# A change to a kernel

A Trainium2 kernel in raw Bass. Each change is traced through the code before it is run; then its result is given, and at the end why.

## The inputs

From the reference program:

~~~python
D_MODEL = 2048
BATCH = 1
SEQ = 256
DEPTH = 1
GLA_HEADS = 4
GLA_HEAD_K = D_MODEL // (2 * GLA_HEADS)
GLA_HEAD_V = D_MODEL // GLA_HEADS
GLA_GATE_RANK = 16
GLA_GATE_NORMALIZER = 16.0
GLA_CHUNK = 64
GLA_QK_W = GLA_HEADS * GLA_HEAD_K
GLA_V_W = GLA_HEADS * GLA_HEAD_V
DSA_HEADS = 16
DSA_HEAD_DIM = D_MODEL // DSA_HEADS
DSA_LATENT = 256
DSA_TOPK = 256
DSA_Q_BLOCK = 128
IDX_HEADS = 16
IDX_DIM = 64
DSA_Q_W = DSA_HEADS * DSA_LATENT
REL_BUCKETS = 32
REL_MAX_DIST = 128
D_FF = 4 * D_MODEL
N_MOD = 6
EPS = 1e-6
IN_SIZES = (GLA_QK_W, GLA_QK_W, GLA_V_W, GLA_GATE_RANK, GLA_V_W,
            DSA_Q_W, DSA_LATENT, IDX_HEADS * IDX_DIM, IDX_DIM, IDX_HEADS,
            D_MODEL, D_MODEL)
N_IN = sum(IN_SIZES)
kernel_name = "hybrid_gla_dsa_gated_parallel"
_drawn_inputs = setup_inputs
def setup_inputs(seed: int = 0) -> dict:
    key = jax.random.key(seed)
    ks = jax.random.split(key, 17)
    f32 = jnp.float32
    D = D_MODEL
    nrm = lambda k, shape, s: jax.random.normal(k, shape, f32) * s
    return {
        "x": nrm(ks[0], (BATCH, SEQ, D), 1.0),
        "c": nrm(ks[1], (BATCH, D), 1.0),
        "w_mod": nrm(ks[2], (DEPTH, D, N_MOD * D), 0.5 * D ** -0.5),
        "b_mod": nrm(ks[3], (DEPTH, N_MOD * D), 0.02),
        "norm1_g": 1.0 + nrm(ks[4], (DEPTH, D), 0.02),
        "w_in": nrm(ks[5], (DEPTH, D, N_IN), D ** -0.5),
        "w_gate_up": nrm(ks[6], (DEPTH, GLA_GATE_RANK, GLA_QK_W), GLA_GATE_RANK ** -0.5),
        "b_gate": nrm(ks[7], (DEPTH, GLA_QK_W), 0.1),
        "gla_norm_g": 1.0 + nrm(ks[8], (DEPTH, GLA_HEAD_V), 0.02),
        "kv_norm_g": 1.0 + nrm(ks[9], (DEPTH, DSA_LATENT), 0.02),
        "w_uv": nrm(ks[10], (DEPTH, DSA_HEADS, DSA_LATENT, DSA_HEAD_DIM), DSA_LATENT ** -0.5),
        "w_out": nrm(ks[11], (DEPTH, D, D), D ** -0.5),
        "norm2_g": 1.0 + nrm(ks[12], (DEPTH, D), 0.02),
        "w_ff1": nrm(ks[13], (DEPTH, D, D_FF), D ** -0.5),
        "w_ff2": nrm(ks[14], (DEPTH, D_FF, D), D_FF ** -0.5),
        "rel_bias": nrm(ks[15], (REL_BUCKETS, DSA_HEADS), 0.5),
        "final_g": 1.0 + nrm(ks[16], (D,), 0.02),
    }
def setup_inputs(seed=0):
    import zlib
    import numpy as np
    out = dict(_drawn_inputs(seed))
    spreads = {}
    factors = {'norm1_g': 8.0,
     'b_gate': 8.0,
     'gla_norm_g': 21.529,
     'kv_norm_g': 46.727,
     'norm2_g': 18.574,
     'rel_bias': 18.617,
     'final_g': 24.891}
    for name, (base, spread) in spreads.items():
        noise = np.random.default_rng([zlib.crc32(name.encode()), seed]).standard_normal(out[name].shape)
        drawn = base * np.exp(spread * noise) if base else spread * noise
        out[name] = __import__('jax').numpy.asarray(drawn.astype(out[name].dtype))
    for name, factor in factors.items():
        out[name] = (out[name] * factor).astype(out[name].dtype)
    return out
~~~

## The kernel

This version passes the check below. Parts that the changes do not touch are left out, as marked.

~~~python
from contextlib import ExitStack
import numpy as np
import concourse.bass as bass
from concourse import mybir
F32 = mybir.dt.float32
F32R = mybir.dt.float32r
U8 = mybir.dt.uint8
ACT = mybir.ActivationFunctionType
ALU = mybir.AluOpType
AX_X = mybir.AxisListType.X
P = 128
D = 2048
S = 256
T = S // P
KT = D // P
W = 512
PIECES = 8
PK = KT // PIECES
# ... lines 19 to 22 left out
H_DSA, LAT, HD = 16, 256, 128
# ... lines 24 to 29 left out
MW = 512
MODS = N_MOD * D // MW
MOD_FIRST = 2 * D // MW
GROUPS = D // W
# ... lines 34 to 44 left out
C_IQ, C_Q, C_K, C_V, C_QL, C_RG, C_GD, C_WO, C_FF = 1, 3, 5, 7, 11, 19, 27, 31, 35
CHUNKS = C_FF + 32
MOD_FROM = 2
JOINT = 0
MOD_ORDER = [n // 2 + (D // MW if n % 2 == 0 else 0) for n in range(MOD_FIRST)]
LEVELS = [1, 2, 4, 8, 16, 32, 64]
PLAN = [(2, 14, 1), (16, 2, 2), (20, 2, 4), (28, 8, 1), (36, 8, 3), (60, 7, 1)]
def group_slot(c):
    return (c - C_FF) % 8
def pa_uses(c):
    sums = int(mod_ends(c))
    if c == 0:
        return GROUPS
    if c == 2:
        return 3
    if 3 <= c <= 11:
        return 1 + sums
    if 12 <= c <= 15:
        return 3 + sums
    if 16 <= c <= 19:
        return 2 + sums
    if 20 <= c <= 27:
        return sums
    if is_gt_stage(c):
        return 1 + sums
    if C_WO < c < C_FF:
        return sums
    if c == C_FF:
        return GROUPS // 2
    if c > C_FF:
        return 1 if 1 <= group_slot(c) <= 4 else 0
    return 0
def pb_uses(c):
    if c == 0:
        return MOD_FIRST
    if c == C_FF:
        return GROUPS // 2
# ... lines 82 to 87 left out
    if c == 8:
        return 2
    if 9 <= c <= 11:
# ... lines 91 to 101 stand in the diff
    return C_GD + 1 <= c <= C_WO
def prefix(f, start=0):
    out = [start]
    for c in range(CHUNKS + 8):
        out.append(out[-1] + f(c))
    return out
SETUP_PA = 1
SETUP_PB = 1
PA_AT, PB_AT = prefix(pa_uses, SETUP_PA), prefix(pb_uses, SETUP_PB)
MOD_AT = prefix(lambda c: mod_ops(c) // PK, MOD_FIRST * PIECES)
FF1_AT = prefix(lambda c: int(c > C_FF and 1 <= group_slot(c) <= 4))
class Pos:
    def __init__(self, first, i=0, stride=0):
        self.first, self.i, self.stride = first, i, stride
        self.n = self.at(range(CHUNKS + 16))
    def at(self, table):
        per = table[self.first + self.stride] - table[self.first]
        return table[self.first] + self.i * per if per else table[self.first]
def run_plan(eng, chunk):
    for first, body, times in PLAN:
# ... lines 122 to 145 left out
def build_layer(nc, x, c, w_mod, b_mod, norm1_g, w_in, w_gate_up, b_gate, gla_norm_g, kv_norm_g,
# ... lines 147 to 162 left out
    with ExitStack() as ctx:
        def sem(name):
            return ctx.enter_context(nc.semaphore(name))
        base = (nc.sbuf_base + 63) // 64 * 64
        KIB = 1024
        at = [base]
# ... lines 169 to 190 left out
        m_sum = place("m_sum", [P, 2, MW])
        r_att = region(6)
        m_sum_b = place("m_sum_b", [P, 2, MW], F32, r_att)
# ... lines 194 to 210 left out
        bias = place("bias", [P, H_DSA, S], F32, r_act + 16 * KIB)
        gate_x = place("gate_x", [P, 8, S], F32, r_act + 16 * KIB)
        gate_e = place("gate_e", [P, 8, S], F32, r_act + 24 * KIB)
# ... lines 214 to 236 left out
        gate1_row = place("gate1_row", [P, D], F32, r_g)
        gate2_row = place("gate2_row", [P, D], F32, r_g + 8 * KIB)
# ... lines 239 to 241 left out
        ones = place("ones", [P, P])
# ... lines 243 to 250 left out
        c_act = place("c_act", [P, KT])
        c_tmp = place("c_tmp", [P, 3, KT])
        iw = place("iw", [P, T, H_IDX])
        st = place("st", [P, 64])
# ... lines 255 to 260 left out
        root, eps = st[:, 28:28 + T], st[:, 36:37]
        ssq_parts = st[:, 40:40 + T * GROUPS].rearrange("p (t j) -> p t j", t=T)
        acc = ctx.enter_context(nc.psum_tensor("acc", [P, 2, T, W], F32))
        pa = ctx.enter_context(nc.psum_tensor("pa", [P, 2, W], F32))
        pb = ctx.enter_context(nc.psum_tensor("pb", [P, 2, W], F32))
        raw_landed = [sem(f"raw_landed{n}") for n in range(RING)]
        hi_ready = sem("hi_ready")
        lo_ready = sem("lo_ready")
        pe_used = sem("pe_used")
        pa_full, pa_read = sem("pa_full"), sem("pa_read")
        pb_full, pb_read = sem("pb_full"), sem("pb_read")
        z_full = sem("z_full")
# ... lines 273 to 278 stand in the diff
        normed_ready = [sem(f"normed_ready{t}") for t in range(T)]
        h_full_ready = sem("h_full_ready")
        x_ssq, root_ready = sem("x_ssq"), sem("root_ready")
        scale_ready = sem("scale_ready")
        h_hi_ready, h_lo_ready = sem("h_hi_ready"), sem("h_lo_ready")
        rows_stored, bias_landed = sem("rows_stored"), sem("bias_landed")
        kv_ssq, misc_ready, kv_chain = sem("kv_ssq"), sem("misc_ready"), sem("kv_chain")
        gate_chain, gate_l_ready = sem("gate_chain"), sem("gate_l_ready")
        decay_ready = sem("decay_ready")
        score_zero, score_steps = sem("score_zero"), sem("score_steps")
        score_masked, topk_steps, mask_ready = sem("score_masked"), sem("topk_steps"), sem("mask_ready")
        wuv_landed = sem("wuv_landed")
        v_ready = sem("v_ready")
        level_diff, level_exp, level_ready = sem("level_diff"), sem("level_exp"), sem("level_ready")
        att_zero = sem("att_zero")
        dsa_steps, prob_ready, inv_ready = sem("dsa_steps"), sem("prob_ready"), sem("inv_ready")
        o_ssq, o_steps = sem("o_ssq"), sem("o_steps")
        gate_steps, merge_steps = sem("gate_steps"), sem("merge_steps")
        split_hi = sem("split_hi")
        diag_ready = sem("diag_ready")
        final_row_landed = sem("final_row_landed")
        x_again = sem("x_again")
        res_steps = sem("res_steps")
        norm_steps = sem("norm_steps")
        square_ready = sem("square_ready")
        out_ready, out_stored = sem("out_ready"), sem("out_stored")
        def raw_count(pos, p):
# ... lines 306 to 311 stand in the diff
            if p + AHEAD < PIECES:
                return pos, p + AHEAD
            return Pos(pos.first + 1, pos.i, pos.stride), p + AHEAD - PIECES
        def width(pos, p=0):
            return MISC if pos.first == JOINT and p % RING < 2 else W
        def h_psum(k, g):
            if k == 0:
                return pa, pa_full, pa_read, PA_AT[0] + g
            if g % 2 == 0:
                return pa, pa_full, pa_read, PA_AT[C_FF] + g // 2
            return pb, pb_full, pb_read, PB_AT[C_FF] + g // 2
        block = ctx.enter_context(nc.Block())
        @block.sync
        def _(sp):
            sp.dma_start(c_act[:, :], c_v).then_inc(c_landed, 16)
            def load_first_mod(n):
                m = MOD_ORDER[n]
                for q in range(PIECES):
                    if n * PIECES + q >= RING:
                        sp.wait_ge(mod_done, (n * PIECES + q - RING + 1) * PK)
                    sp.dma_start(m_raw[:, q % RING, :, :],
                                 w_mod_v[:, q * PK:(q + 1) * PK, m * MW:(m + 1) * MW]).then_inc(
                                     mod_landed[q % RING], 16)
            def load(n, p, view, col, row=0):
                sp.wait_ge(lo_ready, PIECES * n + p - RING + 1)
                k = row + p * PK
                sp.dma_start(w_raw[:, p % RING, :, :], view[:, bass.ds(k, PK), bass.ds(col, W)]).then_inc(
# ... lines 339 to 371 left out
            with sp.Fori(0, FF // D) as g:
                for j in range(D // W):
                    for p in range(PIECES):
                        load(g * 8 + (C_FF + j), p, w_ff1_v, g * D + j * W)
                for j in range(D // W):
                    for p in range(PIECES):
                        load(g * 8 + (C_FF + 4 + j), p, w_ff2_v, j * W, g * KT)
            for j in range(GROUPS):
                cols = slice(j * W, (j + 1) * W)
                sp.wait_ge(out_ready, j + 1)
                sp.dma_start(out_v[:, :, cols], normed[:, :, cols]).then_inc(out_stored, 16)
            sp.wait_ge(out_stored, 16 * GROUPS)
# ... lines 384 to 390 stand in the diff
                [H_DSA, P, KEYS])).then_inc(rows_stored, 16)
            def load_mod(n, q, col):
                pool.wait_ge(mod_done, n * PK + (1 - RING) * PK)
                pool.dma_start(m_raw[:, q % RING, :, :],
                               w_mod_v[:, q * PK:(q + 1) * PK, bass.ds(col, MW)]).then_inc(mod_late[q % RING], 16)
            def load_mods(start, stop):
                for n in range(start, stop):
                    load_mod(n, n % PIECES, n // PIECES * MW)
            def mod_piece(c):
                return MOD_FIRST * PIECES + (c - MOD_FROM) * PIECES // 2
# ... lines 401 to 418 left out
            pool.wait_ge(pa_full, PA_AT[12])
            pool.wait_ge(pb_full, PB_AT[12])
            for half in range(2):
                src = bass.AP(tensor=bias_rows_h, offset=P - 1 + half * 8 * P * KEYS,
                              ap=[[KEYS - 1, P], [P * KEYS, 8], [1, S]])
                pool.dma_start(bias[:, 8 * half:8 * half + 8, :], src).then_inc(bias_landed, 16)
# ... lines 425 to 431 left out
            load_mods(mod_piece(C_WO + 1), MODS * PIECES)
            pool.wait_ge(pb_full, PB_AT[35])
# ... lines 434 to 436 left out
        def _(act):
            def high(pos, p):
                s = p % RING
                act.wait_ge(raw_landed[s], raw_count(pos, p))
                if not (pos.first == JOINT and p < RING):
# ... lines 442 to 447 stand in the diff
                (onehot[:, :], onehot_d), (table[:, :], rel_bias),
                (vec_rows[0:mod_rows, :], b_mod.rearrange("l (a p) -> (l a) p", p=P)),
# ... lines 450 to 452 left out
                (gate_up[:, :], w_gate_up.rearrange("l r n -> (l r) n")),
                (kv_g[:, :], kv_norm_g.to_broadcast([P, LAT])),
# ... lines 455 to 462 stand in the diff
            def part_squares(j):
                cols = slice(j * W, (j + 1) * W)
# ... lines 465 to 467 left out
            def normalise(k):
                take_root(ssq_x, D, norm_steps, NORM_STEPS * k + 1)
                act.wait_ge(norm_steps, NORM_STEPS * (k + 1))
                for g in range(GROUPS):
                    cols = slice(g * W, (g + 1) * W)
                    nc.scalar.activation(normed[:, 1, cols], xs[:, 1, cols], ACT.Copy,
                                         scale=rin_x[:, 1:2]).then_inc(normed_ready[1], 1)
                    if k and g % 2:
                        h_high(k, g // 2)
            def h_high(k, g):
                ps, fulls, frees, use = h_psum(k, g)
                act.wait_ge(fulls, use + 1)
                act.wait_ge(scale_ready, k * GROUPS + g + 1)
                if k or g:
                    act.wait_ge(h_lo_ready, k * GROUPS + g)
# ... lines 483 to 488 left out
                act.wait_ge(h_full_ready, 3 * (k * GROUPS + g + 1))
# ... lines 490 to 492 left out
            def take(pos, func, to=None):
                prev = pos.n - 1
                act.wait_ge(pe_used, PIECES * prev + PIECES)
                if pos.first == C_FF + 1:
                    act.wait_ge(h_lo_ready, 2 * GROUPS)
# ... lines 498 to 510 left out
            def chunk(pos):
                c = pos.first
                for p in range(PIECES):
# ... lines 514 to 521 left out
                    if p == 0 and c == C_FF:
                        part_squares_of(3, 1)
                        normalise(1)
                    at_, q = later(pos, p)
                    if at_.first < CHUNKS:
                        high(at_, q)
                    if c == C_FF and p in (1, 3):
# ... lines 529 to 534 stand in the diff
                            for t in range(T):
                                nc.scalar.activation(junk[:, t, 0:LAT], z[:, t, 0:LAT], ACT.Square,
                                                     accum_out=ssq_kv[:, t:t + 1]).then_inc(kv_ssq, 1)
                            take_root(ssq_kv, LAT, kv_ssq, T)
                        if p == 2:
                            act.wait_ge(pa_full, PA_AT[2] + 1)
                            nc.scalar.activation(kvt[:, :, :].rearrange("p a s -> p (a s)"), pa[:, 0, :], ACT.Copy)
                            nc.scalar.activation(ikt[:, :], pa[:, 1, 0:S], ACT.Copy)
                            nc.scalar.activation(a_t[:, :], pa[0:RANK, 1, S:2 * S], ACT.Copy).then_inc(pa_read, 1)
                        if p == 3:
# ... lines 545 to 562 stand in the diff
                        to = (iqt, qt, kt)[(c - 2) // 2][:, half:half + 4, :]
                        if c == 6:
                            act.wait_ge(score_steps, 4 * H_IDX // 2)
                        ins = copy_pa(to, DK ** -0.5 if c in (4, 5) else 1.0)
                        ins.then_inc(pa_read, 1)
                    if c in (3, 4) and 3 <= p <= 6:
                        k = 4 * (c - 3) + p - 3
                        act.wait_ge(pb_full, PB_AT[3] + k + 1)
                        if k:
                            act.wait_ge(score_steps, 4 * k)
                        ins = nc.scalar.activation(relu[:, :, :], pb[:, :, 0:KEYS], ACT.Relu)
                        ins.then_inc(pb_read, 1)
                    if c in (5, 6) and p in (3, 5):
                        k = 2 * (c - 5) + (p - 3) // 2
                        act.wait_ge(pb_full, PB_AT[5] + k + 1)
                        act.wait_ge(rows_stored, 16)
                        ins = nc.scalar.activation(vals[:, :, k * W:(k + 1) * W], pb[:, :, :], ACT.Copy)
                        ins.then_inc(pb_read, 1)
                    if 8 <= c <= 11 and p in (1, 2):
                        k = 2 * (c - 8) + p - 1
                        act.wait_ge(level_diff, k + 1)
                        nc.scalar.activation(level[k % 2][:, :, :], level[k % 2][:, :, :], ACT.Exp,
                                             scale=1.0 / 16.0).then_inc(level_exp, 1)
                    if 12 <= c <= 19:
                        u = pos.n - 12
                        if p == 1:
                            act.wait_ge(pa_full, pos.at(PA_AT) + 1)
                            ins = copy_pa(q_lat[:, :, :])
                            ins.then_inc(pa_read, 1)
                        if p == 3 and c <= 15:
                            act.wait_ge(pa_full, pos.at(PA_AT) + 2)
# ... lines 594 to 597 left out
                        if p == 4:
                            act.wait_ge(dsa_steps, u * DSA_STEPS + DSA_STEPS)
                            for e in range(2):
                                for t, (a, b) in enumerate(((0, P), (P, KEYS))):
                                    n = 2 * e + t
                                    nc.scalar.activation(logit[:, e, a:b], logit[:, e, a:b], ACT.Exp,
                                                         bias=neg_top[:, 2 * t + e:2 * t + e + 1],
                                                         accum_out=total[:, n:n + 1]).then_inc(prob_ready, 1)
                        last = 2 if c > 15 else 3
                        if p == 6:
                            act.wait_ge(pa_full, pos.at(PA_AT) + last)
                            ins = nc.scalar.activation(prob_t[:, :, :], pa[:, :, 0:KEYS], ACT.Copy)
                            ins.then_inc(pa_read, 1)
                        if p == 7:
                            act.wait_ge(pb_full, pos.at(PB_AT) + 2)
                            act.wait_ge(inv_ready, u + 1)
                            for e in range(2):
                                for t in range(T):
                                    n = 2 * e + t
                                    ins = nc.scalar.activation(y_dsa[:, t, bass.ds((u * 2 + e) * HD, HD)],
# ... lines 618 to 633 stand in the diff
            def part_squares_of(j, k):
                act.wait_ge(res_steps, 2 * (j + 1) + (2 * 16 - 2 * 4) * (k - 1) + (2 * 4 if k > 1 else 0))
                part_squares(j)
            act.wait_ge(x_landed, 16 * T)
            act.wait_ge(ones_ready, 1)
            for j in range(GROUPS):
                part_squares(j)
            normalise(0)
            for g in range(GROUPS):
                for s in range(RING):
                    high(Pos(JOINT), g * RING + s)
                h_high(0, g)
            high(Pos(2), 0)
            high(Pos(2), 1)
            act.wait_ge(pe_used, 2 * PIECES - 2)
            act.wait_ge(h_lo_ready, GROUPS)
            nc.scalar.activation(z[:, :, 0:MISC], acc[:, 0, :, 0:MISC], ACT.Copy).then_inc(z_full, 1)
# ... lines 651 to 655 left out
        def _(dve):
# ... lines 657 to 662 left out
            def mod_add(count, j, sums=m_sum):
                q = j % PIECES
                r = q % RING
                if j < MOD_FIRST * PIECES:
                    dve.wait_ge(mod_landed[r], 16 * (j // RING + 1))
                else:
                    dve.wait_ge(mod_late[r], count * (16 // RING) + (16 - (MOD_FIRST * PIECES + r) * (16 // RING)))
                for a in range(PK):
                    k = q * PK + a
                    s, b = m_raw[:, r, a, :], sums[:, a, :]
                    if q == 0:
                        ins = nc.vector.tensor_scalar(b, s, c_act[:, k:k + 1], None, ALU.mult)
                    else:
# ... lines 676 to 681 stand in the diff
                                              vec_cols[:, bass.ds(m * MB, MB)], ALU.add)
                ins.then_inc(free, 1)
            def inverse_root(of, to, n, count, step, start):
                mean, y, a = st[:, 30:30 + T], st[:, 32:32 + T], st[:, 34:34 + T]
                nc.vector.tensor_scalar(mean, of, 1.0 / n, EPS, ALU.mult, ALU.add).then_inc(step, 1)
                dve.wait_ge(root_ready, count)
# ... lines 688 to 693 left out
                nc.vector.scalar_tensor_tensor(to, a, 1.5, y, ALU.add, ALU.mult).then_inc(step, 1)
            def norm_root(k):
                dve.wait_ge(x_ssq, T * GROUPS * (k + 1))
                nc.vector.tensor_reduce(ssq_x, ssq_parts, AX_X, ALU.add).then_inc(norm_steps, 1)
                dve.wait_ge(norm_steps, NORM_STEPS * k + 1)
                inverse_root(ssq_x, rin_x, D, ROOT_X[k], norm_steps, NORM_STEPS * k + 1)
                dve.wait_ge(norm_steps, NORM_STEPS * (k + 1))
            def normalise(k, g):
                cols = slice(g * W, (g + 1) * W)
                nc.vector.tensor_scalar(normed[:, 0, cols], xs[:, 0, cols], rin_x[:, 0:1], None,
                                        ALU.mult).then_inc(normed_ready[0], 1)
            def h_low(k, g):
                dve.wait_ge(h_hi_ready, k * GROUPS + g + 1)
                nc.vector.tensor_tensor(h_lo[:, 4 * g:4 * g + 4, :].rearrange("p a s -> p (a s)"),
                                        full[:, :, :].rearrange("p a s -> p (a s)"),
                                        h_hi[:, 4 * g:4 * g + 4, :].rearrange("p a s -> p (a s)").bitcast(F32),
                                        ALU.subtract).then_inc(h_lo_ready, 1)
# ... lines 711 to 747 left out
            def chunk(pos):
                c = pos.first
                for p in range(PIECES):
# ... lines 751 to 768 left out
                    if c == 3 and p == 3:
                        dve.wait_ge(gate_l_ready, 1)
                        nc.vector.scalar_tensor_tensor(gate_x[:, :, :], gate_x[:, :, :], 0.0, gate_e[:, :, :],
                                                       ALU.min, ALU.subtract).then_inc(gate_chain, 1)
                    if c == 3 and p == 7:
                        dve.wait_ge(gate_chain, 3)
# ... lines 775 to 780 left out
                    if c in (3, 4) and 3 <= p <= 6:
                        k = 4 * (c - 3) + p - 3
                        dve.wait_ge(pb_read, PB_AT[3] + k + 1)
                        for e in range(2):
                            for t, (a, b) in enumerate(((0, P), (P, KEYS))):
# ... lines 786 to 788 left out
                                nc.vector.scalar_tensor_tensor(
                                    score[:, a:b], relu[:, e, a:b], iw[:, t, 2 * k + e:2 * k + e + 1],
                                    score[:, a:b], ALU.mult, ALU.add).then_inc(score_steps, 1)
                    if c == 5:
                        topk_round(p)
                        if p == 7:
# ... lines 795 to 805 stand in the diff
                        if p == 0:
                            if c == 8:
                                nc.vector.memset(att[:, :, :, :], 0.0).then_inc(att_zero, 1)
                                dve.wait_ge(pa_read, PA_AT[8])
                                dve.wait_ge(decay_ready, 1)
                            level_start(a)
                        if p == 1:
                            level_start(b)
                            if c == 8:
                                level_take(0, pb, pb_read, pb_full, PB_AT[8], lambda: dve.wait_ge(att_zero, 1))
                        if p == 2:
# ... lines 817 to 826 stand in the diff
                                           lambda: dve.wait_ge(pa_read, PA_AT[c] + 1))
                            else:
                                dve.wait_ge(pb_full, use + 1)
                                ins = nc.vector.tensor_copy(att_far[:, :, :].rearrange("p h i -> p (h i)"), pb[:, 0, :])
                                ins.then_inc(pb_read, 1)
                    if 12 <= c <= 19:
                        dsa_side(pos, p)
                    if 20 <= c <= 27:
# ... lines 835 to 845 stand in the diff
                                                          ALU.mult)
                        ins.then_inc(diag_ready, 1)
                    if c > C_FF and 1 <= group_slot(c) <= 4:
                        j = group_slot(c) - 1
                        if p == 1:
# ... lines 851 to 857 stand in the diff
                ins = nc.vector.tensor_tensor(
                    lo[:, 4 * j:4 * j + 4, :].rearrange("p a s -> p (a s)"),
                    pa[:, :, :].rearrange("p a w -> p (a w)"),
                    hi[:, 4 * j:4 * j + 4, :].rearrange("p a s -> p (a s)").bitcast(F32), ALU.subtract)
                ins.then_inc(pa_read, 1)
            def add_result(pos):
                prev = pos.n - 1
                c = pos.first - 1
                j = c - C_WO if c < C_FF else group_slot(c) - 4
                row = gate1_row if c < C_FF else gate2_row
                dve.wait_ge(pe_used, PIECES * prev + PIECES)
                if c == C_WO:
                    dve.wait_ge(x_again, 16 * T)
                    dve.wait_ge(pb_read, PB_AT[32])
# ... lines 872 to 880 left out
            def misc_side(p):
                if p == 0:
                    dve.wait_ge(z_full, 1)
                    dve.wait_ge(normed_ready[1], GROUPS)
# ... lines 885 to 895 left out
                if p == 4:
                    dve.wait_ge(pa_full, PA_AT[2] + 2)
                    dve.wait_ge(pb_full, PB_AT[2] + 1)
                    for b in range(8):
                        ps = (pa, pb)[b // 4][:, b % 4 // 2, (b % 2) * S:(b % 2 + 1) * S]
# ... lines 901 to 915 left out
            def dsa_side(pos, p):
# ... lines 917 to 939 left out
                if p == 4 and pos.first <= 15:
# ... lines 941 to 949 left out
                    ins.then_inc(pa_read, 1)
# ... lines 951 to 955 left out
            def gate_side(pos, p):
# ... lines 957 to 959 left out
                if p == 0:
                    dve.wait_ge(z_full, pos.at(ZF_AT) + 1)
                    dve.wait_ge(pa_read, PA_AT[16])
# ... lines 963 to 970 left out
            def merge_side(pos, p):
                j = pos.first - 28
                if p == 0:
                    dve.wait_ge(z_full, pos.at(ZF_AT) + 1)
                    if j == 0:
                        dve.wait_ge(pb_read, PB_AT[20])
                        dve.wait_ge(gate_steps, GATE_AT[28])
                    y, cols = y_dsa[:, :, j * W:(j + 1) * W], slice(j * W, (j + 1) * W)
# ... lines 979 to 985 stand in the diff
            dve.wait_ge(act_setup, 1)
            nc.vector.tensor_scalar(c_tmp[:, 1, :], c_tmp[:, 0, :], 1.0, None, ALU.add).then_inc(dve_setup, 1)
            dve.wait_ge(dve_setup, 1)
# ... lines 989 to 994 stand in the diff
            ins.then_inc(pa_read, 1)
# ... lines 996 to 1017 stand in the diff
            run_plan(dve, chunk)
            add_result(Pos(CHUNKS))
            norm_root(2)
            dve.wait_ge(final_row_landed, 16)
            for j in range(GROUPS):
# ... lines 1023 to 1028 left out
        def _(pe):
            def transpose_h(k, g):
                ps, fulls, frees, use = h_psum(k, g)
                pe.wait_ge(frees, use)
                for t in range(T):
                    pe.wait_ge(normed_ready[t], k * GROUPS + g + 1)
                for b in range(4):
                    for t in range(T):
                        n = 4 * g + b
                        ins = nc.tensor.transpose(ps[:, b // 2, (b % 2) * S + t * P:(b % 2) * S + (t + 1) * P],
# ... lines 1039 to 1050 stand in the diff
                for b in range(4):
                    for t in range(T):
                        ins = nc.tensor.transpose(pa[:, b // 2, (b % 2) * S + t * P:(b % 2) * S + (t + 1) * P],
                                                  z[:, t, b * P:(b + 1) * P], ident[:, :])
                ins.then_inc(pa_full, 1)
            def level_product(k):
                ps, frees, fulls, use = ((pa, pa_read, pa_full, PA_AT[8 + k // 2]) if k % 2 == 0 else
                                         (pb, pb_read, pb_full, PB_AT[8 + k // 2] + int(k == 1)))
# ... lines 1059 to 1073 left out
            def diagonal_product():
                pe.wait_ge(pa_read, PA_AT[8])
                pe.wait_ge(pb_read, PB_AT[8])
# ... lines 1077 to 1083 left out
                ins.then_inc(pb_full, 1)
# ... lines 1085 to 1094 left out
            def side(pos, p):
# ... lines 1096 to 1098 left out
                if c == 2 and p == 2:
# ... lines 1100 to 1110 left out
                    ins.then_inc(pa_full, 1)
                if c == 2 and p == 4:
                    pe.wait_ge(pa_read, PA_AT[2] + 1)
                    pe.wait_ge(pb_read, PB_AT[2])
                    for b in range(8):
                        ins = nc.tensor.matmul((pa, pb)[b // 4][:, b % 4 // 2, (b % 2) * S:(b % 2 + 1) * S],
                                               gate_up[:, b * P:(b + 1) * P], a_t[:, :], start=True, stop=True)
                        if b == 3:
                            ins.then_inc(pa_full, 1)
                    ins.then_inc(pb_full, 1)
# ... lines 1121 to 1123 left out
                if c in (3, 4) and 3 <= p <= 6:
                    k = 4 * (c - 3) + p - 3
                    pe.wait_ge(pa_read, PA_AT[c])
                    pe.wait_ge(pb_read, PB_AT[3] + k)
# ... lines 1128 to 1132 left out
                    ins.then_inc(pb_full, 1)
                if c in (5, 6) and p in (3, 5):
                    k = 2 * (c - 5) + (p - 3) // 2
                    pe.wait_ge(wuv_landed, 32)
                    pe.wait_ge(pb_read, PB_AT[5] + k)
                    for t in range(T):
                        for a in range(2):
                            ins = nc.tensor.matmul(pb[:, t, :], kvt[:, a, t * P:(t + 1) * P],
                                                   wuv[:, a, 4 * k:4 * k + 4, :].rearrange("p h d -> p (h d)"),
# ... lines 1142 to 1169 stand in the diff
                c = pos.first
                u = pos.n - 12
                if p == 1:
                    pe.wait_ge(z_full, pos.at(ZF_AT) + 1)
                    transpose_z(pos)
                if p == 2:
                    pe.wait_ge(pa_read, pos.at(PA_AT) + 1)
                    pe.wait_ge(pb_read, pos.at(PB_AT))
# ... lines 1178 to 1182 left out
                    ins.then_inc(pb_full, 1)
                if p == 3 and c <= 15:
# ... lines 1185 to 1187 left out
                    pe.wait_ge(pb_read, PB_AT[12])
                    pe.wait_ge(pa_read, PA_AT[c] + 1)
                    nc.tensor.matmul(pa[:, 0, :], att[:, g, 0, :], v[:, 0, cols], start=True, stop=True)
                    nc.tensor.matmul(pa[:, 1, :], att_far[:, g, :], v[:, 0, cols], start=True, stop=False)
                    nc.tensor.matmul(pa[:, 1, :], att[:, g, 1, :], v[:, 1, cols], start=False,
                                     stop=True).then_inc(pa_full, 1)
                if p == 6:
                    pe.wait_ge(prob_ready, (u + 1) * 4)
                    pe.wait_ge(pa_read, pos.at(PA_AT) + (2 if c <= 15 else 1))
# ... lines 1197 to 1200 left out
                    ins.then_inc(pa_full, 1)
                if p == 7:
                    pe.wait_ge(pa_read, pos.at(PA_AT) + (3 if c <= 15 else 2))
# ... lines 1204 to 1214 left out
            def chunk(pos):
# ... lines 1216 to 1225 left out
                for p in range(PIECES):
# ... lines 1227 to 1229 left out
                    pe.wait_ge(lo_ready, PIECES * pos.n + (p + 1))
                    if c == C_FF:
                        pe.wait_ge(h_lo_ready, GROUPS + p // 2 + 1)
                    if C_WO <= c < C_FF and p % 2 == 0:
                        pe.wait_ge(pa_read, PA_AT[C_GD + 1 + p // 2] + 1)
                    if c >= C_FF and group_slot(c) == 4 and p % 2 == 0:
                        pe.wait_ge(pa_read, pos.at(PA_AT) + (p // 2 - 2))
                    products(c, p, p % RING, W, hi, lo)
            def products(c, p, s, n, hi, lo):
                for a in range(PK):
                    k = p * PK + a
                    for t in range(T):
# ... lines 1242 to 1245 left out
                        ins = nc.tensor.matmul(to, x_lo, w_hi[:, s, a, 0:n], start=False, stop=(k == KT - 1))
                ins.then_inc(pe_used, 1)
            pe.wait_ge(consts_landed, 16 * 11)
            nc.tensor.transpose(pa[:, 0, 0:P], vec_rows[:, :], ident[:, :])
            nc.tensor.transpose(pa[:, 1, 0:8], gate_rows[:, :], ident[0:8, 0:8]).then_inc(pa_full, 1)
            nc.tensor.matmul(pb[0:H_DSA, 0, 0:KEYS], table[:, :], onehot[:, :], start=True, stop=True).then_inc(pb_full, 1)
            pe.wait_ge(ones_ready, 1)
# ... lines 1253 to 1259 stand in the diff
                    products(s // 2, 2 * g + s % 2, s, width(Pos(JOINT), s), h_hi, h_lo)
            run_plan(pe, chunk)
DSA_STEPS = 6
RES_AT = prefix(lambda c: int(C_WO < c <= C_FF or (c > C_FF and group_slot(c) in (0, 5, 6, 7)) ))
SPLIT_AT = prefix(lambda c: int(C_GD < c <= C_WO or (c > C_FF and 1 <= group_slot(c) <= 4)))
# ... lines 1265 to 1267 left out
ZF_AT = prefix(lambda c: int(c == 0 or 2 <= c <= 7 or 12 <= c <= C_WO or (c > C_FF and 1 <= group_slot(c) <= 4)))
# ... lines 1269 to 1290 left out
~~~

## The check

Each version is built for the chip and then run in the instruction-level simulator with its race detector on. The run must end, and the outputs must be finite and agree with the reference within bounds. A version can fail by a data race, a semaphore race, a deadlock, NaN or inf, wrong values, a read of memory that it has not written, or a refusal by the build. The simulator fills memory that was never written with NaN and refuses most reads of bytes that still belong to an earlier tile.

## Change 1, to the kernel above

~~~diff
--- before.py
+++ after.py
@@ -91,11 +91,13 @@
         return 1
     if 12 <= c <= 19:
         return 2
-    if c in (29, 34):
+    if c in (30, 34):
         return 4
     return 0
 def mod_ops(c):
     return KT // 2 if MOD_FROM <= c < MOD_FROM + 2 * (MODS - MOD_FIRST) else 0
+def mod_slots(c):
+    return (4, 5, 6, 6) if 8 <= c <= 11 else (0, 1, 2, 3)
 def mod_ends(c):
     return mod_ops(c) > 0 and c % 2 == 1
 def is_gt_stage(c):
@@ -273,6 +275,7 @@
         mod_landed = [sem(f"mod_landed{n}") for n in range(RING)]
         mod_late = [sem(f"mod_late{n}") for n in range(RING)]
         mod_done = sem("mod_done")
+        mod_merged = sem("mod_merged")
         x_landed, c_landed, consts_landed = sem("x_landed"), sem("c_landed"), sem("consts_landed")
         ones_ready = sem("ones_ready")
         act_setup, dve_setup = sem("act_setup"), sem("dve_setup")
@@ -306,6 +309,9 @@
             if pos.first == JOINT:
                 return (48 if p % RING < 2 else 16) * (p // RING + 1)
             return (192 if p % RING < 2 else 64) + 16 * (2 * (pos.n - 2) + p // RING + 1)
+        def mod_of(pos):
+            m = MOD_AT[pos.first] // PIECES
+            return pos.i + m if pos.stride else m
         def piece_no(pos, p):
             return p if pos.first == JOINT else PIECES * pos.n + p
         def later(pos, p):
@@ -384,7 +390,7 @@
             sp.wait_ge(rows_stored, 16)
         @block.gpsimd
         def _(pool):
-            pool.wait_ge(pa_full, PA_AT[1])
+            pool.wait_ge(h_lo_ready, GROUPS)
             for a in range(2):
                 pool.dma_start(wuv[:, a, :, :], w_uv_v[:, a, :, :]).then_inc(wuv_landed, 16)
             pool.dma_start(bias_rows, rows[:, :].rearrange("h (a j) -> h a j", a=1).to_broadcast(
@@ -442,6 +448,8 @@
                     act.wait_ge(pe_used, piece_no(pos, p - RING + 1))
                 n = width(pos, p)
                 nc.scalar.activation(w_hi[:, s, :, 0:n], w_raw[:, s, :, 0:n], ACT.Copy).then_inc(hi_ready, 1)
+            act.wait_ge(c_landed, 16)
+            nc.scalar.activation(c_tmp[:, 0, :], c_act[:, :], ACT.Exp, scale=-1.0).then_inc(act_setup, 1)
             mod_rows, g_rows = N_MOD * KT, KT
             for to, of in (
                 (ident[:, :], ident_d), (masks[:, :, :].rearrange("p a b -> p (a b)"), masks_d),
@@ -455,8 +463,6 @@
                 (gla_g[:, :], gla_norm_g.to_broadcast([P, DV])),
             ):
                 act.dma_start(to, of).then_inc(consts_landed, 16)
-            act.wait_ge(c_landed, 16)
-            nc.scalar.activation(c_tmp[:, 0, :], c_act[:, :], ACT.Exp, scale=-1.0).then_inc(act_setup, 1)
             def take_root(of, n, ready, count):
                 act.wait_ge(ready, count)
                 nc.scalar.activation(root, of, ACT.Sqrt, bias=eps, scale=1.0 / n).then_inc(root_ready, 1)
@@ -529,6 +535,8 @@
                         h_high(1, 2 + p // 2)
                     if p == 2 and (C_WO + 1 <= c < C_FF or c > CHUNKS - 4):
                         part_squares_of(c - C_WO - 1 if c < C_FF else c - CHUNKS + 3, 1 + int(c > C_FF))
+                    if p == 7 and c in (C_FF - 1, CHUNKS - 1):
+                        nc.scalar.activation(st[:, 37:38], eps, ACT.Sqrt)
                     if c == 2:
                         if p == 0:
                             act.wait_ge(z_full, 1)
@@ -545,18 +553,17 @@
                             act.wait_ge(kv_chain, ROOT_STEPS + T)
                             act.wait_ge(misc_ready, 1)
                             nc.scalar.activation(z[:, :, :], acc[:, 1, :, :], ACT.Copy).then_inc(z_full, 1)
-                    if c == 3 and p in (1, 2, 3):
-                        if p == 1:
-                            act.wait_ge(pb_read, PB_AT[2] + 1)
-                            nc.scalar.activation(gate_e[:, :, :], gate_x[:, :, :], ACT.Abs).then_inc(gate_chain, 1)
-                        if p == 2:
-                            act.wait_ge(gate_chain, 1)
-                            nc.scalar.activation(gate_e[:, :, :], gate_e[:, :, :], ACT.Exp,
-                                                 scale=-1.0).then_inc(gate_chain, 1)
-                        if p == 3:
-                            act.wait_ge(gate_chain, 2)
-                            nc.scalar.activation(gate_e[:, :, :], gate_e[:, :, :], ACT.Ln,
-                                                 bias=1.0).then_inc(gate_l_ready, 1)
+                    if c == 2 and p == 6:
+                        act.wait_ge(pb_read, PB_AT[2] + 1)
+                        nc.scalar.activation(gate_e[:, :, :], gate_x[:, :, :], ACT.Abs).then_inc(gate_chain, 1)
+                    if c == 2 and p == 7:
+                        act.wait_ge(gate_chain, 1)
+                        nc.scalar.activation(gate_e[:, :, :], gate_e[:, :, :], ACT.Exp,
+                                             scale=-1.0).then_inc(gate_chain, 1)
+                    if c == 3 and p == 1:
+                        act.wait_ge(gate_chain, 2)
+                        nc.scalar.activation(gate_e[:, :, :], gate_e[:, :, :], ACT.Ln,
+                                             bias=1.0).then_inc(gate_l_ready, 1)
                     if 2 <= c <= 7 and p == (5 if c == 2 else 2):
                         act.wait_ge(pa_full, pos.at(PA_AT) + (3 if c == 2 else 1))
                         half = 4 * (c % 2)
@@ -618,16 +625,16 @@
                                                                pb[:, 0, n * P:(n + 1) * P], ACT.Copy,
                                                                scale=inv_total[:, n:n + 1])
                             ins.then_inc(pb_read, 1)
-                    if is_gt_stage(c) and p == 3:
+                    if is_gt_stage(c) and p == 4:
                         j = c - 28
                         act.wait_ge(pa_full, pos.at(PA_AT) + 1)
                         copy_pa(m_hi[:, 4 * j:4 * j + 4, :]).then_inc(split_hi, 1)
-                    if c in (29, 34) and 2 <= p <= 5:
+                    if c in (30, 34) and 2 <= p <= 5:
                         act.wait_ge(pb_full, pos.at(PB_AT) + p - 1)
-                        row = gate1_row if c == 29 else gate2_row
+                        row = gate1_row if c == 30 else gate2_row
                         ins = nc.scalar.activation(row[:, (p - 2) * W:(p - 1) * W], pb[:, 0, :], ACT.Copy)
                         ins.then_inc(pb_read, 1)
-                    if c > C_FF and 1 <= group_slot(c) <= 4 and p == 3:
+                    if c > C_FF and 1 <= group_slot(c) <= 4 and p == 4:
                         j = group_slot(c) - 1
                         act.wait_ge(pa_full, pos.at(PA_AT) + 1)
                         copy_pa(u_hi[:, 4 * j:4 * j + 4, :]).then_inc(split_hi, 1)
@@ -676,6 +683,9 @@
                         dve.wait_ge(mod_done, count * PK + (a - 1))
                         ins = nc.vector.scalar_tensor_tensor(b, s, c_act[:, k:k + 1], b, ALU.mult, ALU.add)
                     ins.then_inc(mod_done, 1)
+            def mod_merge(count, sums=m_sum):
+                dve.wait_ge(mod_done, count)
+                nc.vector.tensor_tensor(sums[:, 0, :], sums[:, 0, :], sums[:, 1, :], ALU.add).then_inc(mod_merged, 1)
             def mod_take(m, ps, full_, free, use):
                 dve.wait_ge(full_, use + 1)
                 ins = nc.vector.tensor_tensor(mod_cols[:, bass.ds(m * MB, MB)], ps[:, 0, 0:MB],
@@ -795,11 +805,13 @@
                             dve.wait_ge(topk_steps, 4 * (TOPK // 8))
                             nc.vector.tensor_scalar(mask[:, :], left[1][:, :], BETWEEN, NEG, ALU.is_gt,
                                                     ALU.mult).then_inc(topk_steps, 1)
-                    if mod_ops(c) and p < PIECES // 2:
-                        mod_add(pos.at(MOD_AT) + p, MOD_AT[c] + p)
+                    for n in range(4):
+                        if mod_ops(c) and mod_slots(c)[n] == p:
+                            mod_add(pos.at(MOD_AT) + n, MOD_AT[c] + n)
+                            if mod_ends(c) and n == 3:
+                                mod_merge((pos.at(MOD_AT) + 4) * PK)
                     if mod_ends(c) and p == 7:
-                        m = MOD_AT[c] // PIECES
-                        mod_take(pos.i + m if pos.stride else m, pa, pa_full, pa_read,
+                        mod_take(mod_of(pos), pa, pa_full, pa_read,
                                  pos.at(PA_AT) + pa_uses(c) - 1)
                     if 8 <= c <= 11:
                         a, b = 2 * (c - 8), 2 * (c - 8) + 1
@@ -817,10 +829,10 @@
                             level_scale(a)
                         if p == 3:
                             level_scale(b)
-                        if p == 4:
+                        if p == 6:
                             level_take(1 + a, pa, pa_read, pa_full, PA_AT[c],
                                        lambda: dve.wait_ge(pb_read, PB_AT[c] + int(c == 8)))
-                        if p == 6:
+                        if p == 7:
                             use = PB_AT[c] + int(c == 8)
                             if c < 11:
                                 level_take(1 + b, pb, pb_read, pb_full, use,
@@ -835,11 +847,11 @@
                         gate_side(pos, p)
                     if is_gt_stage(c):
                         merge_side(pos, p)
-                    if c in (29, 34) and 1 <= p <= 4:
+                    if c in (30, 34) and 1 <= p <= 4:
                         r = 4 * int(c == 34) + p - 1
                         if r:
-                            dve.wait_ge(pb_full, PB_AT[29] + r)
-                        dve.wait_ge(pa_read, PA_AT[12 if c == 29 else 34])
+                            dve.wait_ge(pb_full, PB_AT[30] + r)
+                        dve.wait_ge(pa_read, PA_AT[12 if c == 30 else 34])
                         for b in range(4):
                             n = (2 if c == 29 else 5) * KT + 4 * (p - 1) + b
                             ins = nc.vector.tensor_scalar(diag[:, b, :], ident[:, :], mod_cols[:, n:n + 1], None,
@@ -851,7 +863,7 @@
                             dve.wait_ge(z_full, pos.at(ZF_AT) + 1)
                             nc.vector.tensor_tensor(z[:, :, :], z[:, :, :], z[:, :, :], ALU.mult).then_inc(
                                 square_ready, 1)
-                        if p == 3:
+                        if p == 4:
                             split_low(pos, u_hi, u_lo, j)
             def split_low(pos, hi, lo, j):
                 dve.wait_ge(split_hi, pos.at(SPLIT_AT) + 1)
@@ -979,7 +991,7 @@
                     nc.vector.tensor_tensor(y, y, z[:, :, :], ALU.mult).then_inc(merge_steps, 1)
                     dve.wait_ge(merge_steps, 2 * j + 1)
                     nc.vector.tensor_tensor(z[:, :, :], v[:, :, cols], y, ALU.add).then_inc(merge_steps, 1)
-                if p == 3:
+                if p == 4:
                     split_low(pos, m_hi, m_lo, j)
             nc.vector.memset(eps, EPS)
             nc.vector.memset(ones[:, :], 1.0).then_inc(ones_ready, 1)
@@ -989,6 +1001,14 @@
             nc.vector.reciprocal(c_tmp[:, 2, :], c_tmp[:, 1, :]).then_inc(dve_setup, 1)
             dve.wait_ge(dve_setup, 2)
             nc.vector.tensor_tensor(c_act[:, :], c_act[:, :], c_tmp[:, 2, :], ALU.mult).then_inc(dve_setup, 1)
+            dve.wait_ge(dve_setup, 3)
+            def first_mods(n, start, stop):
+                sums = (m_sum_b, m_sum)[n % 2]
+                for q in range(start, stop):
+                    mod_add(n * PIECES + q, n * PIECES + q, sums)
+                if stop == PIECES:
+                    mod_merge((n + 1) * KT, sums)
+            first_mods(0, 0, PIECES)
             dve.wait_ge(pa_full, 1)
             nc.vector.tensor_copy(vec_cols[:, :], pa[:, 0, 0:P])
             ins = nc.vector.tensor_copy(gate_cols[:, :], pa[:, 1, 0:8])
@@ -996,22 +1016,24 @@
             dve.wait_ge(pb_full, 1)
             ins = nc.vector.tensor_copy(rows[:, :], pb[0:H_DSA, 0, 0:KEYS])
             ins.then_inc(pb_read, 1)
-            dve.wait_ge(dve_setup, 3)
-            dve.wait_ge(pa_read, 1)
             for g in range(GROUPS):
-                for n in (2 * g, 2 * g + 1):
-                    for q in range(PIECES):
-                        mod_add(n * PIECES + q, n * PIECES + q, (m_sum_b, m_sum)[n % 2])
-                        if n == 1 and q == 4:
-                            norm_root(0)
-                            for j in range(GROUPS):
-                                normalise(0, j)
-                mod_take(MOD_ORDER[2 * g], pb, pb_full, pb_read, PB_AT[0] + 2 * g)
+                if g:
+                    first_mods(2 * g, 3, PIECES)
                 for s in range(RING):
+                    first_mods(2 * g + 1, 2 * s, 2 * s + 2)
+                    if g == 0 and s == 1:
+                        norm_root(0)
+                        for j in range(GROUPS):
+                            normalise(0, j)
                     low(Pos(JOINT), g * RING + s)
+                    if s == 1:
+                        dve.wait_ge(pa_read, 1)
+                        mod_take(MOD_ORDER[2 * g], pb, pb_full, pb_read, PB_AT[0] + 2 * g)
                 mod_take(MOD_ORDER[2 * g + 1], pb, pb_full, pb_read, PB_AT[0] + 2 * g + 1)
                 dve.wait_ge(pb_read, PB_AT[0] + 2 * g + 2)
                 h_scales(0, g, g).then_inc(scale_ready, 1)
+                if g < GROUPS - 1:
+                    first_mods(2 * g + 2, 0, 3)
                 h_low(0, g)
             for p in range(AHEAD):
                 low(Pos(2), p)
@@ -1039,12 +1061,11 @@
                                                   normed[:, t, n * P:(n + 1) * P], ident[:, :])
                 ins.then_inc(fulls, 1)
             def sum_mod(count, ps, full_, free, use, sums=m_sum):
-                pe.wait_ge(mod_done, count)
+                pe.wait_ge(mod_merged, count)
                 pe.wait_ge(free, use)
                 for b in range(MB):
-                    for a in range(2):
-                        ins = nc.tensor.matmul(ps[:, 0, b:b + 1], sums[:, a, b * P:(b + 1) * P], ones[:, 0:1],
-                                               start=(a == 0), stop=(a == 1))
+                    ins = nc.tensor.matmul(ps[:, 0, b:b + 1], sums[:, 0, b * P:(b + 1) * P], ones[:, 0:1],
+                                           start=True, stop=True)
                 ins.then_inc(full_, 1)
             def transpose_z(pos, used=0):
                 pe.wait_ge(pa_read, pos.at(PA_AT) + used)
@@ -1142,28 +1163,28 @@
                                                    start=(a == 0), stop=(a == 1))
                     ins.then_inc(pb_full, 1)
                 if mod_ends(c) and p == 7:
-                    sum_mod(pos.at(MOD_AT) * PK + KT // 2, pa, pa_full, pa_read, pos.at(PA_AT) + pa_uses(c) - 1)
+                    sum_mod(mod_of(pos) + 1, pa, pa_full, pa_read, pos.at(PA_AT) + pa_uses(c) - 1)
                 if 8 <= c <= 11:
                     if c == 8 and p == 1:
                         diagonal_product()
-                    if p == 4:
+                    if p == 5:
                         level_product(2 * (c - 8))
-                    if p == 5:
+                    if p == 6:
                         level_product(2 * (c - 8) + 1)
                 if 12 <= c <= 19:
                     dsa(pos, p)
-                if is_gt_stage(c) and p == 2:
+                if is_gt_stage(c) and p == 3:
                     pe.wait_ge(merge_steps, 2 * (c - 28) + 2)
                     transpose_z(pos)
-                if c in (29, 34) and 2 <= p <= 5:
+                if c in (30, 34) and 2 <= p <= 5:
                     r = 4 * int(c == 34) + p - 2
                     pe.wait_ge(diag_ready, r + 1)
-                    pe.wait_ge(pb_read, PB_AT[29] + r)
+                    pe.wait_ge(pb_read, PB_AT[30] + r)
                     for b in range(4):
                         ins = nc.tensor.matmul(pb[:, 0, b * P:(b + 1) * P], ones[:, :], diag[:, b, :],
                                                start=True, stop=True)
                     ins.then_inc(pb_full, 1)
-                if c > C_FF and 1 <= group_slot(c) <= 4 and p == 2:
+                if c > C_FF and 1 <= group_slot(c) <= 4 and p == 3:
                     pe.wait_ge(square_ready, pos.at(FF1_AT) + 1)
                     transpose_z(pos)
             def dsa(pos, p):
@@ -1253,7 +1274,7 @@
             for g in range(GROUPS):
                 transpose_h(0, g)
                 for n in (2 * g, 2 * g + 1):
-                    sum_mod((n + 1) * KT, pb, pb_full, pb_read, PB_AT[0] + n, (m_sum_b, m_sum)[n % 2])
+                    sum_mod(n + 1, pb, pb_full, pb_read, PB_AT[0] + n, (m_sum_b, m_sum)[n % 2])
                 for s in range(RING):
                     pe.wait_ge(lo_ready, g * RING + s + 1)
                     pe.wait_ge(h_lo_ready, g + 1)
~~~

### Trace

1. Hunks in diff order.
- `pb_uses`: the four PB uses of chunk 29 move to chunk 30; new `mod_slots`.
- New semaphore `mod_merged`; new `mod_of(pos)`.
- Pool's first wait becomes `h_lo_ready >= GROUPS`.
- ACT: the `c_tmp` Exp moves ahead of the constant DMAs.
- ACT: a dummy Sqrt into `st[:, 37:38]` at p 7 of chunks 34 and CHUNKS-1.
- ACT: the Abs/Exp/Ln chain on `gate_e` moves to chunk 2 p 6, p 7 and chunk 3 p 1.
- ACT: `m_hi`/`u_hi` copies go from p 3 to p 4; gate row copies from chunk 29 to 30.
- DVE: new `mod_merge`; `mod_add` spread by `mod_slots`; level takes to p 6/7; diag block to chunk 30; `split_low` to p 4.
- DVE start: `first_mods`, with a rewritten joint loop holding `norm_root(0)`, `normalise`, `low`, `mod_take`, `h_scales`, `h_low`.
- PE: `sum_mod` waits `mod_merged` and does one matmul per column; level, transpose and gate row products shift.

2. PB counts. GROUPS = 2048/512 = 4. With uses at 30, PB_AT[30] equals PB_AT[29], and PB_AT[31] through PB_AT[34] are PB_AT[30]+4. Chunk 30 uses r = 0..3, chunk 34 uses r = 4..7; DVE and PE use base PB_AT[30], and ACT uses `pos.at(PB_AT)`. `add_result` waits PB_AT[32], after the first four reads. The counts agree.

3. Does the diag block follow its move wholly? `if c in (30, 34) and 1 <= p <= 4:` encloses the unchanged line `n = (2 if c == 29 else 5) * KT + 4 * (p - 1) + b`. At c = 30 the condition is false, so n = 5*16 + 4(p-1) + b = 80..95, where `gate1_row` should get 32..47. Both chunks now read 80..95.

4. Are columns 80..95 written by chunk 30? Each m fills MB = 4 columns. MOD_FIRST is 8, and MOD_AT gives m = 8 at chunk 3, with one more per odd chunk: m = 20 at 27, 21 at 29, 22 at 31, 23 at 33. At chunk 30, p 3 reads 88..91 (m = 22) and p 4 reads 92..95 (m = 23), before their `mod_take`. So a run that reached chunk 30 would read unwritten bytes of `mod_cols`. This stands as a fault; whether the run gets there depends on the start.

5. `mod_merged` counts. In the joint part `sum_mod(n + 1, ...)` wants 1..8, and each `first_mods` reaching PIECES merges once. At chunk 3, MOD_AT[3] = 64 + 4 = 68, `mod_of` gives 8, and PE waits for 9. The merge waits `(68 + 4) * 2` = 144 = 9*16 increments of `mod_done`. The values match. `m_sum` is rewritten only after `mod_take`, which waits for the PE product, so the overwrite is ordered.

6. Chunks 8..11, odd, p 6 and p 7. `mod_slots` (4, 5, 6, 6) places pieces 2 and 3 and the merge at p 6. PE's `sum_mod` at p 7 waits `pa_read` PA_AT[c]+1, which the `level_take` at p 6 supplies. At p 7 DVE does `mod_take` first, then the PB take, whose product PE issued at p 6. No cycle appears there.

7. The DVE start. `first_mods(0, 0, PIECES)` runs 8 pieces on `m_sum_b` and needs `mod_landed` and `c_act`. `dve.wait_ge(dve_setup, 3)` covers `c_act`, and ACT's Exp, moved forward, needs only `c_landed`. The refill wait on `mod_done` is met as pieces finish. The `vec_cols` copy waits `pa_full >= 1`, from PE's transpose after `consts_landed`, whose DMAs ACT has issued. This stretch moves.

8. The first joint trip, g = 0, RING = 4 (pieces 2s..2s+1 over s = 0..3 make 8). At s = 0 DVE runs `first_mods(1, 0, 2)`; then `if g == 0 and s == 1:` is false; then `low(Pos(JOINT), 0)`. So the first `low` precedes `norm_root(0)`. What does that `low` need? It forms the remainder of the raw weight and `w_hi`, and `hi_ready` is the semaphore that announces `w_hi`; the body of `low` is left out. `hi_ready` is incremented in one printed place, `high`.

9. When does ACT reach the first `high`? Its printed sequence is `part_squares(j)` four times, `normalise(0)`, then `high(Pos(JOINT), g * RING + s)`. `normalise(0)` starts with `take_root(ssq_x, D, norm_steps, NORM_STEPS * k + 1)`, that is `act.wait_ge(norm_steps, 1)`, followed by `act.wait_ge(norm_steps, NORM_STEPS * (k + 1))`. ACT cannot reach `high` before `norm_steps` rises.

10. Who raises `norm_steps`? In the printed code `norm_root` on DVE does, first by its `tensor_reduce(ssq_x, ...)`. The old call at `n == 1 and q == 4` came before any `low` of group 0; it is removed, and the new call sits at s = 1. DVE therefore stops in `low(JOINT, 0)` on `hi_ready >= 1`, ACT stops in `normalise(0)` on `norm_steps >= 1`, and each is the other's only supplier. The Trainium skill's VectorE and ScalarE queues are strict FIFO, so nothing behind either wait can pass it.

11. Could another engine break the cycle? PE's `transpose_h(0, 0)` waits `normed_ready`, which both stopped engines feed. Pool waits `h_lo_ready`, also from DVE. SP only loads. None increments `hi_ready` or `norm_steps`. If `low` had no wait on `hi_ready`, it would read `w_hi` before any write, so it would fail anyway; as a subtraction from a buffer guarded by that semaphore, the wait is the sensible reading.

12. Remaining places, briefly. The dummy Sqrt reads `eps`, set at DVE's start, and writes `st` column 37, outside 36 and 40 onward. `gate_chain` values keep their order: Abs 1, Exp 2, DVE 3. PE's z transposes at p 3 and the copies and splits at p 4 shift together.

13. Weighing. The wrong column index at chunk 30 lies far behind the cycle of steps 8 to 10, which is met in the first joint group on every schedule. The forecast is a hang: DVE in `low(Pos(JOINT), 0)` and ACT in `normalise(0)` wait on each other. The unseen body of `low` is the one reservation.

Verdict before the run: it deadlocks (chance of passing: 2 in 100).

### Result

The version deadlocked.

~~~text
DeadlockException: Deadlock detected!
simulate(): machine quiescent with 15 timeline(s) still parked — deadlock:
  Core 0: DVE waits for ACT, ACT waits for DVE.
  The program has branches, so an instruction said to be still to come may never run.
  Core 0: DVE is stuck at I-3895 (TensorTensor, kernel.py:668): hi_ready (Sem104) is 0 and must be >= 1. ACT I
~~~

## Trying a fix

Steps 8 to 10 found it: DVE's TensorTensor waits for `hi_ready` 1 at 0, and ACT waits for DVE; the message is cut at ACT. With ACT's `normalise(0)` ahead of its first `high`, `norm_root(0)` must precede the first `low`, and s = 0 does that. Steps 3 and 4's stale `c == 29` is mended too.

~~~diff
--- before.py
+++ after.py
@@ -854,5 +854,5 @@
                         dve.wait_ge(pa_read, PA_AT[12 if c == 30 else 34])
                         for b in range(4):
-                            n = (2 if c == 29 else 5) * KT + 4 * (p - 1) + b
+                            n = (2 if c == 30 else 5) * KT + 4 * (p - 1) + b
                             ins = nc.vector.tensor_scalar(diag[:, b, :], ident[:, :], mod_cols[:, n:n + 1], None,
                                                           ALU.mult)
@@ -1022,5 +1022,5 @@
                 for s in range(RING):
                     first_mods(2 * g + 1, 2 * s, 2 * s + 2)
-                    if g == 0 and s == 1:
+                    if g == 0 and s == 0:
                         norm_root(0)
                         for j in range(GROUPS):
~~~

DVE now raises `norm_steps` before its first `low`, so ACT can finish `normalise(0)` and reach `high`. Chunk 30 reads columns 32..47, filled by chunk 9. The risk is the left-out load order on SP: only ten modulation pieces are added before that `low`, and a weight load placed behind piece 15 would wait for twelve. ACT waiting for DVE shows that x had landed already, so a pass is likelier than not. Chance of passing: 73 in 100.

The patched version passed the check.

The run confirms that the program ends with values in bounds, though not on a chip. It removes the order risk that the forecast drew from SP's left-out lines. The patch cures the wait cycle; it gives up only that `low(Pos(JOINT), 0)` and pieces 2 and 3 of product 1 come before `norm_root(0)`. With ACT's order unchanged, this wait cycle asks only that the block come before the first `low`, so `s == 0` is one place for it and not the only one. A place ahead of the `for s in range(RING):` loop, with only eight pieces added, was not run, and it rests on SP's left-out load order. The column hunk was not tested alone, so the run does not show that the old index fails by itself.

## Why change 1 failed

The deciding rule: two waits on two engines never end when the only supplier of each stands behind the other wait. The code gives that order, and with ACT and DVE strict FIFO a chip would hang too. Before the change, `norm_root(0)` ran at `n == 1 and q == 4`, ahead of every `low`.

The second fault's rule: an index that selects by chunk number must move with its block.

The trace in hindsight. Steps 8 to 10 decided it. The message confirms DVE's wait on `hi_ready` and that ACT waits for DVE; it is cut before it names ACT's semaphore, so `norm_steps` comes from the printed code. One side remark is false: step 11's "SP only loads". SP also stores, by `sp.dma_start(out_v[:, :, cols], normed[:, :, cols])`; it still raises neither semaphore of the cycle in the printed code. Step 8 rested on the left-out body of `low`; the result settles that it waits for `hi_ready`. RING = 4 was inferred, its line being left out. Step 4's second fault recounts correctly: by chunk 30 m = 21 is the last taken, so columns 88..95 are unwritten. The patched version does not have it; the outcome that step 4 forecast was not run.

To carry over. When a producer call such as `norm_root(0)` is moved later past a wait on another engine, list what that engine must wait for before it can supply that wait. When a stage moves to another chunk number, search the whole body for the old number.
